# Hybrid encoder layer with state-space scan, attention and squared-ReLU MLP

A Trainium2 kernel in Tile, and a series of changes to it. Each change is traced through the code, then its result is given.

The kernel traces the layer as a list of quanta: input projections, eight scan groups with attention between them, an output mix, and an MLP in four parts. The large matmuls split their fp32 operands into a high and a low F32R part and take three products, as in `mm3`. The mix and the second MLP matrix go through `fold`, a seven-product block scheme whose weight sums `T1` to `T4` are first built in DRAM by copies and accumulating DMAs. Tile supplies every semaphore and slot. `Planner` simulates the trace under data and slot-reuse edges (`pre`) and order edges (`turn`), and `chain` then fixes the instruction order on each engine.

## The inputs

The reference program's inputs, by name, type and shape:

~~~text
x: float32 [1, 512, 1024]
pre_mix_norm: float32 [1, 1024]
w_in: float32 [1, 1024, 9792]
b_gate: float32 [1, 2048]
conv_w: float32 [1, 5, 1, 4096]
conv_b: float32 [1, 4096]
dt_bias: float32 [1, 2, 32]
a_log: float32 [1, 2, 32]
d_skip: float32 [1, 32]
ssd_norm: float32 [1, 2048]
w_ssd_out: float32 [1, 2048, 1024]
attn_sink: float32 [1, 16]
rel_bias_table: float32 [32, 16]
w_attn_out: float32 [1, 1024, 1024]
w_o: float32 [1, 1024, 1024]
post_mix_norm: float32 [1, 1024]
pre_mlp_norm: float32 [1, 1024]
w_mlp_in: float32 [1, 1024, 4096]
w_mlp_out: float32 [1, 4096, 1024]
post_mlp_norm: float32 [1, 1024]
~~~

## The kernel

This version passes the check below. Parts that the changes do not touch are left out, as marked.

~~~python
import math
from collections import deque
from contextlib import ExitStack
import numpy as np
import concourse.bass as bass
import concourse.tile as tile
from concourse import mybir
F32 = mybir.dt.float32
F32R = mybir.dt.float32r
AF = mybir.ActivationFunctionType
ALU = mybir.AluOpType
AX = mybir.AxisListType
PSUM = bass.MemoryType.PSUM
DRAM = bass.MemoryType.DRAM
S, D = 512, 1024
NT = 4
EPS = 1e-6
NEG = -1.0e30
C_Z, C_X, C_B, C_C, C_DT = 0, 2048, 4096, 5120, 6144
C_Q, C_K, C_V, C_GS, C_GA = 6208, 7232, 7488, 7744, 8768
CHUNKS = (1, 0, 2, 3)
ORDER = "xxBCzz"
SLOTS, RAW, SPL, PP, AHEAD, SPARE = 67, 3, 3, 3, 4, 6
LO_MIX = "vp"
LO_DOWN = "p", "p", "p", "vp"
WARM = 13
LO_V = "pvpvpvpv"
SCAN = dict(load=3, weigh=(-2, -0.5), states=(0, 1), prep=(0, 1.5, 3, 4.5), outs=(2.5, 5.5), rms=9, finish=12,
            x_flip=2, b_flip=2)
LAST = dict(SCAN, prep=(0, 1, 3, 4), outs=(2.5, 5.5), rms=8, finish=10)
HEADS = dict(scores=0, flip=2, values=3.5)
FETCH = 2
BUCKET_STARTS = (1, 2, 3, 4, 5, 6, 7, 8, 12, 16, 23, 32, 46, 64, 91)
def host_constants():
    i = np.arange(128)
    cst = np.zeros((128, 512), np.float32)
    cst[:, 0:128] = i[:, None] == i[None, :]
    cst[:, 128:256] = i[:, None] <= i[None, :]
    cst[:, 256:384] = i[:, None] >= i[None, :]
    cst[:, 384:512] = 1.0
    rel = np.arange(512) - 255
    bucket = np.searchsorted(np.array(BUCKET_STARTS), np.abs(rel), side="right")
    bucket = np.where(rel > 0, bucket + 16, bucket)
    hot = np.zeros((33, 512), np.float32)
    hot[bucket, np.arange(512)] = 1.0
    hot[32] = np.abs(rel) > 128
    return cst, hot
class Slots:
    def __init__(self, pool, n, tags):
        self.pool, self.free, self.slot, self.n, self.tags = pool, deque(range(n)), {}, 0, tags
    def get(self, name, shape=(128, 512), dtype=F32):
        s = self.free.popleft()
        self.n += 1
        t = self.pool.tile(list(shape), dtype, tag=f"s{s}", name=f"{name}_{self.n}", bufs=1)
        self.tags[t.tensor.name] = f"s{s}", 1
        self.slot[id(t)] = (s, t)
        return t
    def put(self, *tiles):
        for t in tiles:
            self.free.append(self.slot.pop(id(t))[0])
class Planner:
    HOLD = 4000
    OVERLAP = {"ACT": 95, "DVE": 78, "POOL": 37, "PE": 0, "SP": 0}
    AFTER = {"ACT": 35, "DVE": 34, "POOL": 80, "PE": 53, "SP": 60}
    def __init__(self, instructions, tags, held=()):
        names = {"PE": "PE", "DVE": "DVE", "Activation": "ACT", "Pool": "POOL", "SP": "SP"}
        self.ins = [i for i in instructions if type(i).__name__ != "BassTilePoolBoundary"]
        self.eng = [names[str(i.engine).split(".")[-1]] for i in self.ins]
        self.tags = tags
        self.depend()
        last = None
        for n, i in enumerate(self.ins):
            if self.eng[n] == "PE":
                last = n
            elif i.name in held:
                self.turn[n].add(last)
                self.next[last].append(n)
        self.cost = [self.duration(n) for n in range(len(self.ins))]
        self.kind = [self.matmul_kind(n) if e == "PE" else None for n, e in enumerate(self.eng)]
    def matmul_kind(self, n):
        i = self.ins[n]
        outs, ins = self.operands(i.outs), self.operands(i.ins)
        return ins[0].dtype == F32R, i.tile_size[1] == 64 and outs[0].ap[0][1] == 64
    @staticmethod
    def change(a, b):
        t = 0 if a is None or a[1] == b[1] else 190 if b[1] else 147
        return t + (87 if a is not None and b[0] and not a[0] else 0)
    def next_matmul(self, some, ready, t, kind):
        now = sorted(n for n in some if ready[n] <= t)
        first = now[0]
        if kind is None or self.kind[first] == kind:
            return first
        same = [n for n in now if self.kind[n] == kind]
        if not kind[0]:
            other = [n for n in now if not self.kind[n][0]]
            return (same or other or now)[0]
        return same[0] if same and min(ready[n] for n in now if self.kind[n] != kind) > t - self.HOLD else first
    @staticmethod
    def operands(aps):
        return [b for a in aps if (b := getattr(a, "bass_ap", None)) is not None]
    @staticmethod
    def region(ap):
        dims = [list(d) for d in ap.ap]
        step = dims[0][0]
        if step == 0 or ap.tensor.name.startswith(("brow", "csT", "csE", "rrow")):
            lo = ap.offset
            hi = lo + sum(s * (n - 1) for s, n in dims)
            return 0, 1, ((1 << (hi - lo + 1)) - 1) << lo
        p0, f0 = divmod(ap.offset, step)
        at = [f0]
        for s, n in dims[1:]:
            at = [a + s * k for a in at for k in range(n)] if s not in (1, -1) or len(at) > 1 else at
            if s in (1, -1) and len(at) == 1 and len(dims) == 2:
                a = at[0] if s == 1 else at[0] - n + 1
                return p0, p0 + dims[0][1], ((1 << n) - 1) << a
            if s in (1, -1) and len(at) == 1:
                at = [at[0] + s * k for k in range(n)]
        m = 0
        for a in at:
            m |= 1 << a
        return p0, p0 + dims[0][1], m
    def depend(self):
        self.pre = [set() for _ in self.ins]
        live, users, ring, seen, first, base, behind = {}, {}, {}, {}, {}, {}, {}
        self.turn = [set() for _ in self.ins]
        for n, i in enumerate(self.ins):
            for write, aps in ((False, i.ins), (True, i.outs)):
                for ap in self.operands(aps):
                    name = ap.tensor.name
                    if name.startswith(("in_", "out_")):
                        continue
                    if name not in users:
                        users[name], live[name] = set(), []
                        if name in self.tags:
                            tag, bufs = self.tags[name]
                            held = ring.setdefault(tag, [])
                            held.append(name)
                            if len(held) > 1:
                                behind[name] = first[held[-2]]
                            first[name] = n
                            if len(held) > bufs:
                                base[name] = users[held[-1 - bufs]]
                                live.pop(held[-1 - bufs])
                    if write and name in behind:
                        self.turn[n].add(behind[name])
                    key = (name, ap.offset, tuple(map(tuple, ap.ap)))
                    if key not in seen:
                        seen[key] = self.region(ap)
                    p0, p1, m = seen[key]
                    kept = []
                    psum = name.startswith(("ps_", "pp_"))
                    for u, w, q0, q1, k in live[name]:
                        hit = q0 < p1 and p0 < q1 and k & m
                        if u != n and (hit and (w or write) or psum):
                            self.pre[n].add(u)
                        if not (u != n and (psum or write and hit and p0 <= q0 and q1 <= p1 and k & ~m == 0)):
                            kept.append((u, w, q0, q1, k))
                    if name in base and not any(u in self.pre[n] for u, *_ in live[name]):
                        self.pre[n] |= base[name]
                    kept.append((n, write, p0, p1, m))
                    live[name] = kept
                    users[name].add(n)
        self.post, self.next = [[] for _ in self.ins], [[] for _ in self.ins]
        for n, p in enumerate(self.pre):
            p.discard(n)
            self.turn[n] -= p
            self.turn[n].discard(n)
            for u in p:
                self.post[u].append(n)
            for u in self.turn[n]:
                self.next[u].append(n)
    def duration(self, n):
        i, e = self.ins[n], self.eng[n]
        outs, ins = self.operands(i.outs), self.operands(i.ins)
        size = lambda ap: math.prod(d[1] for d in list(ap.ap)[1:])
        w = max([size(a) for a in outs + ins])
        psum = any(a.tensor.name.startswith(("ps_", "pp_")) for a in outs + ins)
        kind = type(i).__name__
        if e == "PE":
            w = size(outs[0])
            if ins[0].dtype == F32R:
                return 13.5 + w / 2.4, False
            c = (2.2 + w / 1.2) if i.is_transpose else (4.4 + w / 0.6)
            return (c / 2 if i.tile_size[1] == 64 and outs[0].ap[0][1] == 64 else c), False
        if e == "SP":
            return (600 if list(outs[0].ap)[0][1] == 64 else 375), False
        wide = sum(1 for a in ins if size(a) == w and w > 1)
        columns = sum(1 for a in ins if size(a) == 1 and w > 1)
        if e == "ACT" and "DMA" in kind:
            return 400, False
        if e == "ACT":
            c = (170 if psum else 205) + 0.82 * w + (175 if len(outs) > 1 else 0)
            return c + (85 if columns else 0) * (w < 512 or columns > 1), False
        if e == "POOL":
            if "DMA" in kind:
                return 1200, False
            if "pow" in str(getattr(i, "op", "")):
                return (1020 if w > 1 else 545), True
            return (190 if w <= 4 else 180 + 2.15 * w), bool(ins)
        if wide >= 2:
            return 158 + 1.04 * w + (45 if columns else 0), not psum
        if kind == "InstTensorScalarPtr" and not psum:
            return 220 + 0.51 * w, True
        return 150 + 1.04 * w, False
    def deadlines(self):
        at, t = {}, 0.0
        for n, e in enumerate(self.eng):
            if e == "PE":
                at[n] = t
                t += self.cost[n][0]
        late = [0.0] * len(self.ins)
        for n in reversed(range(len(self.ins))):
            e, c = self.eng[n], self.cost[n][0]
            if e == "PE":
                late[n] = at[n]
                continue
            c += 4000 if "DMA" in type(self.ins[n]).__name__ else 0
            late[n] = min([late[s] - self.AFTER[self.eng[s]] for s in self.post[n]] + [t + 5000.0]) - c
        return late
    COLD, LEAD, TAIL = 5600, 1000, 1300
    def transfer(self, n):
        dst, src = self.operands(self.ins[n].outs)[0], self.operands(self.ins[n].ins)[0]
        size = 4 * math.prod(d[1] for d in dst.ap)
        rows = {"rrow": 70, "csT": 120, "csE": 100, "in_w_in": 270, "in_w_mlp_in": 270, "in_w_ssd_out": 270, "in_w_attn_out": 270}
        return size / rows.get(src.tensor.name.rsplit("_", 1)[0].rstrip("01234567") if src.tensor.name.startswith(("cs", "rrow")) else src.tensor.name, 100 if size < 2 ** 17 else 310)
    def plan(self, wait=0.3):
        late = self.deadlines()
        left = [len(p) + len(q) for p, q in zip(self.pre, self.turn)]
        ready = [0.0] * len(self.ins)
        avail = {e: [] for e in self.OVERLAP}
        key = [n if self.eng[n] == "PE" else late[n] for n in range(len(self.ins))]
        for n, k in enumerate(left):
            if not k:
                avail[self.eng[n]].append(n)
        free = dict.fromkeys(self.OVERLAP, 0.0)
        port = {"DVE": 0.0, "POOL": 0.0}
        queue, kind, landed = 0.0, None, []
        order, self.when = {e: [] for e in self.OVERLAP}, {}
        for _ in self.ins:
            best = None
            for e, some in avail.items():
                if some:
                    t = max(free[e], min(ready[n] for n in some))
                    if best is None or t < best[0]:
                        best = t, e
            t, e = best
            some = avail[e]
            if e == "PE":
                n = self.next_matmul(some, ready, t, kind)
            else:
                n = min((n for n in some if ready[n] <= t), key=lambda n: (key[n], n))
# ... lines 252 to 254 left out
            some.remove(n)
            order[e].append(n)
            t = self.when[n] = max(t, ready[n])
            c, locks = self.cost[n]
            c *= 2 if e == "PE" and t < self.COLD else 1
            end = t + c
            if e == "SP":
                queue = max(queue, t + self.LEAD) + self.transfer(n)
                free[e], end = end, queue + self.TAIL
                landed.append(end)
                if len(landed) >= 8:
                    free[e] = max(free[e], sorted(landed)[-8])
            elif e == "POOL" and "DMA" in type(self.ins[n]).__name__:
                queue = max(queue, end + self.LEAD) + 2 * self.transfer(n)
                free[e], end = end, queue + self.TAIL
            elif e == "PE":
                end += self.change(kind, self.kind[n])
                kind = self.kind[n]
                free[e], end = end, end + 160
            else:
                if locks:
                    other = "POOL" if e == "DVE" else "DVE"
                    end += max(0.0, port[other] - t - 145)
                    port[e] = end
                free[e] = end - self.OVERLAP[e]
                end += 2500 if "DMA" in type(self.ins[n]).__name__ else 0
            for s in self.post[n]:
                same = self.eng[s] == e == "PE"
                ready[s] = max(ready[s], free[e] if same else end + self.AFTER[self.eng[s]])
                left[s] -= 1
                if not left[s]:
                    avail[self.eng[s]].append(s)
            for s in self.next[n]:
                ready[s] = max(ready[s], t)
                left[s] -= 1
                if not left[s]:
# ... lines 291 to 293 left out
class Quantum:
    def __init__(self, chunks, run, release=None):
        self.chunks, self.run = chunks, run
        self.release = len(chunks) if release is None else release
class Trunk:
    def __init__(self, ctx, tc, ins, out, dbg=None):
# ... lines 300 to 303 left out
        pool = lambda name, **kw: ctx.enter_context(tc.tile_pool(name=name, bufs=1, **kw))
# ... lines 305 to 315 left out
    def name(self, s):
        self.n += 1
        return f"{s}_{self.n}"
    def show(self, key, ap):
        if key in self.dbg:
            self.nc.sync.dma_start(self.dbg[key], ap)
    def bank(self, tag, shape=(128, 512)):
        bufs = {"pp": PP, "ps": 8 - PP}[tag]
        t = self.pm.tile([128, 512], F32, tag=tag, name=self.name(tag), bufs=bufs)
        self.tags[t.tensor.name] = tag, bufs
        return t
    def const(self, name, shape, dtype=F32):
        return self.cp.tile(list(shape), dtype, tag=name, name=name)
    def tmp(self, tag, shape, bufs=2, dtype=F32):
        t = self.cp.tile(list(shape), dtype, tag=tag, name=self.name(tag), bufs=bufs)
        self.tags[t.tensor.name] = tag, bufs
        return t
    def bcast_row(self, dst, dram, n, off=0):
        src = bass.AP(tensor=dram.tensor, offset=dram.offset + off, ap=[[0, 128], [1, n]])
        self.nc.sync.dma_start(dst, src)
    def rsqrt_mean(self, out, ssq, n, eps=EPS):
# ... lines 337 to 342 left out
        nc.gpsimd.tensor_tensor(out, out, self.mhalf[:, 0:1].to_broadcast([128, w]), op=ALU.pow)
    def mm(self, out, lhsT, rhs, start, stop, more=False):
        self.nc.tensor.matmul(out, lhsT, rhs, start=start, stop=stop, skip_group_check=more)
    def tr(self, out, src):
        n = src.shape[0]
        self.nc.tensor.transpose(out, src, self.ident[:n, :n])
    def mm3(self, ps, a, b, first, last, more=False):
        self.mm(ps, a[0], b[0], first, False, more)
        self.mm(ps, a[0], b[1], False, False, more)
        self.mm(ps, a[1], b[0], False, last, more)
    def split(self, hi, lo, src, scale=None):
        nc = self.nc
        if scale is None:
            nc.scalar.copy(hi, src)
            nc.vector.tensor_tensor(lo, src, hi.bitcast(F32), op=ALU.subtract)
        else:
            nc.scalar.activation(hi, src, AF.Copy, scale=scale)
            nc.vector.scalar_tensor_tensor(lo, src, scale, hi.bitcast(F32), op0=ALU.mult, op1=ALU.subtract)
    def split_by(self, hi, lo, src, g):
        self.nc.scalar.activation(hi, src, AF.Copy, scale=g)
        self.nc.vector.scalar_tensor_tensor(lo, src, g, hi.bitcast(F32), op0=ALU.mult, op1=ALU.subtract)
    def at(self, q, fn):
        self.acts.setdefault(max(q, self.now), []).append(fn)
    def later(self, d, fn):
        self.at(self.now + 1 + d, fn)
    def add(self, *quanta):
        self.quanta.extend(quanta)
    def weight_parts(self):
        hi = self.wp.tile([128, 1024], F32R, tag="wh", name=self.name("wh"), bufs=SPL)
        self.tags[hi.tensor.name] = "wh", SPL
        lo = self.wp.tile([128, 1024], F32R, tag="wl", name=self.name("wl"), bufs=SPL)
        self.tags[lo.tensor.name] = "wl", SPL
        return hi, lo
    def chunk_raw(self, i):
# ... lines 377 to 380 left out
        raw = self.wp.tile([128, 1024], F32, tag="wr", name=self.name("wr"), bufs=RAW)
# ... lines 382 to 384 left out
    def chunk_split(self, i):
# ... lines 386 to 391 left out
        hi = self.wp.tile([128, 1024], F32R, tag="wh", name=self.name("wh"), bufs=SPL)
# ... lines 393 to 400 left out
        lo = self.wp.tile([128, 1024], F32R, tag="wl", name=self.name("wl"), bufs=SPL)
# ... lines 402 to 424 left out
    def chain(self):
        plan = Planner(self.nc.cur_bb.bb.instructions, self.tags, self.late)
        info = mybir.DependencyInfo(mybir.DependencyClass.NoSync, mybir.DependencyReason.DATA)
        for order in plan.plan().values():
            for a, b in zip(order, order[1:]):
                self.tc.add_manual_dep(plan.ins[b], plan.ins[a].name, info, reason="planned order")
    def emit(self, q):
        while q in self.acts:
            for fn in self.acts.pop(q):
                fn()
    def run_quanta(self):
# ... lines 436 to 448 left out
        self.chain()
    def cm(self, w, c, act, done, eng="pppp"):
        nk = w.shape[0] // 128
        chunks = [(w[k0 * 128:(k0 + 8) * 128, c:c + 128].rearrange("(k p) n -> p k n", p=128), 8, 128, eng)
# ... lines 453 to 463 left out
    def start(self):
# ... lines 465 to 483 left out
        def load_x(t):
            self.x0[t] = [get("x") for _ in range(2)]
            for j in range(2):
                nc.sync.dma_start(self.x0[t][j], self.d_x[0, t * 128:(t + 1) * 128, j * 512:(j + 1) * 512])
        def load_v(k0, k1):
            w = self.wp.tile([128, 1024], F32, tag="wr", name=self.name("wr"), bufs=RAW)
# ... lines 490 to 540 left out
    def later_constants(self):
        cst = self.const("cst", [128, 384])
        self.U, self.L, self.ones = (cst[:, i * 128:(i + 1) * 128] for i in range(3))
        self.UL = cst[:, :256].rearrange("p (d s) -> p d s", d=2)
        self.nc.sync.dma_start(cst, self.d_cst[:, 128:])
# ... lines 546 to 563 left out
    def norm_rows(self, name):
        g = [self.slots.get(name) for _ in range(2)]
        for j in range(2):
            self.bcast_row(g[j], self.__dict__["d_" + name], 512, j * 512)
        return g
# ... lines 569 to 591 left out
    def bias_rows(self):
# ... lines 593 to 602 left out
        self.brow = self.dp.tile([16, 512], F32, name="brow")
# ... lines 604 to 607 left out
    def v_quantum(self, some, after):
        nc = self.nc
        def run(_):
            ps = [self.bank("ps" if t else "pp") for t in some]
            for lowest in (False, True):
                for t, p in zip(some, ps):
                    tok = slice(t * 128, (t + 1) * 128)
                    for a, b in ((0, 1),) if lowest else ((0, 0), (1, 0)):
                        if (t, a, b) == (some[0], 1, 0):
                            for u in after:
                                self.norm_x(u)
                        for k in range(8):
                            self.mm(p[:, :320], self.h[k][a][:, tok], self.wv[k][b], a + b + k == 0, b == 1 and k == 7)
            for t, p in zip(some, ps):
                if t % 2 == 0:
                    self.V.append(self.slots.get("V", (128, 2, 256)))
                nc.scalar.copy(self.V[t // 2][:, t % 2], p[:, :256])
                nc.vector.tensor_tensor(self.dtv[:, t], p[:, 256:320], self.dt_bias[:, 0], op=ALU.add)
            if t == 3:
                for a in self.wv:
                    self.slots.put(*a)
                self.dt_math()
        return Quantum([], run)
    def dt_math(self):
# ... lines 632 to 670 left out
        def rows():
# ... lines 672 to 677 left out
            self.csT = self.dp.tile([64, 512], F32, name="csT")
            self.csE = self.dp.tile([64, 512], F32, name="csE")
# ... lines 680 to 686 left out
    def kv_quanta(self):
        nc = self.nc
        get = self.slots.get
        self.KH, self.KL, self.V = [], [], []
        def k_done(ps):
            for j in range(2):
                a = slice(j * 64, j * 64 + 64)
                b = slice(64 - j * 64, 128 - j * 64)
                KH, KL = get("KH", dtype=F32R), get("KL", dtype=F32R)
                nc.scalar.copy(KH[a], ps[a])
                nc.vector.tensor_tensor(KL[a], ps[a], KH[a].bitcast(F32), op=ALU.subtract)
                nc.scalar.copy(KH[b], ps[a])
                nc.scalar.copy(KL[b], KL[a].bitcast(F32))
                self.KH.append(KH)
                self.KL.append(KL)
        hh = lambda: self.h
        return [self.cm(self.d_w_in, C_K + 128 * i, hh, k_done) for i in range(2)]
    def backward(self, ap):
        return ap.rearrange("p (n t) -> p n t", t=128)[:, :, ::-1]
    def q_quantum(self, i):
        nc = self.nc
        blocks = lambda ap: ap.rearrange("p (n t) -> p n t", t=128)
        def done(ps):
            for u in range(2):
                a = slice(u * 64, u * 64 + 64)
                b = slice(64 - u * 64, 128 - u * 64)
                q = self.slots.get("Q", dtype=F32R)
                self.Q[2 * i + u] = q
                back = self.backward(ps[a])
                nc.scalar.activation(blocks(q[a]), back, AF.Copy, scale=0.125)
                nc.vector.scalar_tensor_tensor(blocks(q[b]), back, 0.125, blocks(q[a]).bitcast(F32), op0=ALU.mult, op1=ALU.subtract)
        return self.cm(self.d_w_in, C_Q + 128 * i, lambda: self.h, done)
    def attn_bias(self, h):
        bt = self.bt[h] = self.slots.get("bt", (128, 384))
        base = self.brow[h:h + 1]
        self.nc.sync.dma_start(bt, bass.AP(tensor=base.tensor, offset=base.offset, ap=[[1, 128], [1, 384]]))
    def attn_scores(self, h):
# ... lines 724 to 727 left out
        P = []
# ... lines 729 to 763 left out
    def attn_values(self, k):
        T = [self.T.pop(2 * k + u) for u in range(2)]
# ... lines 766 to 783 left out
    def gate_quantum(self, m, dst):
        def done(ps):
            t = dst[m] = self.slots.get("gate")
            self.nc.scalar.activation(t, ps, AF.Tanh, bias=self.gbias(m), scale=0.5)
# ... lines 788 to 790 left out
    def spill(self, m):
        t = self.gate.pop(m)
        self.nc.sync.dma_start(self.gd[(m - 8) * 128:(m - 7) * 128], t)
        self.slots.put(t)
    def fetch(self, m):
        t = self.gate[m] = self.slots.get("gate")
        self.nc.sync.dma_start(t, self.gd[(m - 8) * 128:(m - 7) * 128])
    def attn_out_quantum(self, m):
        def done(ps):
            t = self.gate[8 + m]
            self.nc.vector.scalar_tensor_tensor(t, t, 1.0, ps, op0=ALU.add, op1=ALU.mult)
# ... lines 802 to 806 left out
    def conv(self, u, ps, b):
        nc = self.nc
        nc.scalar.activation(u, ps, AF.Identity, scale=self.wtap(2, b), bias=self.cbias(b))
        for t in (0, 1, 3, 4):
            d = t - 2
            a, e = max(0, -d), S - max(0, d)
            nc.vector.scalar_tensor_tensor(u[:, a:e], ps[:, a + d:e + d], self.wtap(t, b), u[:, a:e],
                                           op0=ALU.mult, op1=ALU.add)
    def silu2(self, out, half, scale=1.0):
        th = self.slots.get("th")
        self.nc.scalar.activation(th, half, AF.Tanh, scale=scale)
        self.nc.vector.scalar_tensor_tensor(out, th, 1.0, half, op0=ALU.add, op1=ALU.mult)
        self.slots.put(th)
    def ssd_quanta(self, g):
# ... lines 821 to 839 left out
        def x_done(i):
            def done(ps):
                u = get("u")
                self.conv(u, ps, 2 * g + i)
# ... lines 844 to 854 left out
        def bc_done(key, blk):
            def done(ps):
                u = get(key)
                self.conv(u, ps, blk)
# ... lines 859 to 863 left out
        def z_done(i):
            def done(ps):
                if i == 0:
                    st["z"] = [get("z", (128, 2, 2, 128)) for _ in range(2)]
# ... lines 868 to 882 left out
    def ssd_steps(self, g):
# ... lines 884 to 892 left out
        ch, ps = [{} for _ in range(4)], {}
        def weigh(cs):
            st.setdefault("xd", {})
            for c in cs:
# ... lines 897 to 967 left out
        def outs(j):
            def run():
# ... lines 970 to 972 left out
                for c in cs:
                    yo = yos[c] = self.bank("ps").rearrange("p (d i t) -> p d i t", d=2, i=2)
                    for d in dirs[3 - c]:
                        for i in range(2):
                            S = st["enter"][c][:, d * 256 + i * 128:d * 256 + (i + 1) * 128]
# ... lines 978 to 986 left out
                for c in cs:
                    dd = slice(dirs[3 - c][0], dirs[3 - c][-1] + 1)
                    E = ch[c]["E"]
# ... lines 990 to 1010 left out
        def rms():
# ... lines 1012 to 1017 left out
            row = self.dp.tile([2, 512], F32, name=f"rrow{g}")
# ... lines 1019 to 1086 left out
    def wide(self):
        t = []
        for i in range(4):
            a = self.sp.tile([128, 4, 512], F32R, tag=f"b{i}", name=self.name("b"), bufs=1)
# ... lines 1091 to 1093 left out
    def twin(self, name):
        return self.slots.get(name + "h", dtype=F32R), self.slots.get(name + "l", dtype=F32R)
    @staticmethod
    def halves(p):
        return tuple(x[:, :256] for x in p), tuple(x[:, 256:] for x in p)
# ... lines 1099 to 1125 left out
        def part(k0, k1, c, n):
            return w[k0 * 128:k1 * 128, c:c + n].rearrange("(k p) n -> p k n", p=128), k1 - k0, n, "p"
# ... lines 1128 to 1143 left out
    def reload_x1(self):
        for t in range(NT):
            for j in range(2):
                x1 = self.x1[t][j] = self.slots.get("x1")
                self.nc.sync.dma_start(x1, self.x1d[t * 128:(t + 1) * 128, j * 512:(j + 1) * 512])
    def load_x(self):
        self.x1d = self.dp.tile([512, 1024], F32, name="x1d")
# ... lines 1151 to 1155 left out
        self.x2 = {}
        for t in range(NT):
            self.x2[t] = [self.slots.get("x2") for _ in range(2)]
            for a, b in zip(self.x2[t], self.x1[t]):
                self.nc.scalar.activation(a, b, AF.Copy, scale=self.rst0[:, t:t + 1])
    def held_back(self, fn):
        n = len(self.nc.cur_bb.bb.instructions)
        fn()
        self.late |= {i.name for i in self.nc.cur_bb.bb.instructions[n:]}
    def sums_in_dram(self, name, src, q, pace):
        nc = self.nc
        t = {f"T{i}": self.dp.tile([512, 512], F32, name=f"{name}t{i}") for i in range(1, 5)}
        def copy(a, b):
            return lambda: nc.sync.dma_start(t[a], src(*b) if type(b) is tuple else t[b])
        def plus(a, b):
            return lambda: nc.gpsimd.dma_start(t[a], src(*b), accum_op=ALU.add)
        steps = [copy("T1", (0, 0)), plus("T1", (0, 1)), copy("T3", (0, 1)), plus("T3", (1, 1)),
                 copy("T2", "T1"), plus("T2", (1, 1)), copy("T4", "T2"), plus("T4", (1, 0))]
        for i, fn in enumerate(steps):
            self.at(q + pace * i, lambda fn=fn: self.held_back(fn))
        return t
    def mix_quanta(self):
        steps = [("A11", "B11", "X", [(0, 0)]), ("A12", "B21", "Z", [(0, 0)]), ("S2", "T2", "X", [(0, 1)]), ("S1", "T1", "Y", [(1, 1)]),
                 ("S4", "B22", "Y", [(0, 1)]), ("S3", "T3", "X", [(1, 1)]), ("A22", "T4", "X", [(1, 0)])]
        acc, left = {}, {(t, j): 0 if t > 1 and j == 0 else 1 for t in range(4) for j in range(2)}
        def src(i, j, k):
            r0 = (4 * i + k) * 128
            return self.d_w_o[0, r0:r0 + 128, j * 512:(j + 1) * 512]
        def done(t, j, ps, _, minus):
            if (t, j) not in acc:
                acc[t, j] = self.slots.get("h2")
                if minus:
                    self.nc.scalar.activation(acc[t, j], ps, AF.Copy, scale=-1.0)
                else:
                    self.nc.scalar.copy(acc[t, j], ps)
            else:
                left[t, j] -= 1
                self.nc.vector.tensor_tensor(acc[t, j], acc[t, j], ps, op=ALU.subtract if minus else ALU.add)
            if all((t, i) in acc and left[t, i] == 0 for i in range(2)):
                self.mix_done(t, [acc[t, i] for i in range(2)])
        return self.fold([(s, False) for s in steps], src, self.mf, self.mheld, done, LO_MIX, dict(X="pp", Y="ps", Z="ps"), self.wot)
# ... lines 1197 to 1231 left out
    def flip_h2(self, t2):
        nc = self.nc
        if t2 == 0:
            self.h2 = self.wide()[1]
        tok = slice(t2 * 256, (t2 + 1) * 256)
        for k in range(0, 8, 2):
            ps = self.bank("ps")
            for i in range(2):
                for t in range(2):
                    cols = slice(((k + i) % 4) * 128, ((k + i) % 4 + 1) * 128)
                    self.tr(ps[:, i * 256 + t * 128:i * 256 + (t + 1) * 128], self.h2t[2 * t2 + t][k // 4][:, cols])
            for i in range(2):
                hi, lo = self.h2[k + i]
                self.split_by(hi[:, tok], lo[:, tok], ps[:, i * 256:(i + 1) * 256], self.g3(k + i))
        for t in range(2 * t2, 2 * t2 + 2):
            self.slots.put(*self.h2t[t])
    def up_done(self, ps, i):
        nc = self.nc
        part, i = divmod(i, 8)
        r = self.slots.get("r")
        nc.scalar.activation(r, ps, AF.Relu)
        parts = [(ps, slice(0, 512))] if i % 2 else [(ps, slice(0, 256)), (r, slice(256, 512))]
        for dst, tok in parts:
            nc.vector.scalar_tensor_tensor(dst[:, tok], ps[:, tok], 0.0, r[:, tok], op0=ALU.max, op1=ALU.mult)
        self.pair.extend(dst[:, tok] for dst, tok in parts)
        if i % 2 == 0:
            self.pair.append(r)
            return
        self.combine(part, i // 2)
        self.slots.put(r)
    def combine(self, part, k):
        nc = self.nc
        get, put = self.slots.get, self.slots.put
        a11, a21, r, b = self.pair
        self.pair = []
        lo, hi = slice(0, 256), slice(256, 512)
        tt = nc.vector.tensor_tensor
        s, t = get("fs"), get("ft")
        fa, fs, ft = [(get("fh", dtype=F32R), get("fl", dtype=F32R)) for _ in range(3)]
        c = get("fc", dtype=F32R)
        A11, S2, S3 = [tuple(x[:, lo] for x in p) for p in (fa, fs, ft)]
        A12, S1, S4 = [tuple(x[:, hi] for x in p) for p in (fa, fs, ft)]
        A22 = c[:, lo], c[:, hi]
        self.split(*A11, a11)
        self.split(*A12, b[:, lo])
        self.split(*A22, b[:, hi])
        tt(s[:, hi], a21, b[:, hi], op=ALU.subtract)
        tt(s[:, lo], s[:, hi], a11, op=ALU.subtract)
        tt(t[:, lo], a11, a21, op=ALU.subtract)
        put(r)
        tt(t[:, hi], b[:, lo], s[:, lo], op=ALU.add)
        self.split(*fs, s)
        self.split(*ft, t)
        put(s, t)
        self.f.setdefault((part, k), {}).update({"A11": A11, "A12": A12, "A22": A22, "S1": S1, "S2": S2, "S3": S3, "S4": S4})
        self.held[part].append({"A12": fa, "S1": fs, "S4": ft, "A22": (c,)})
    @staticmethod
    def block(i):
        part, n = divmod(i, 8)
        return 8 * part + n // 2 + 4 * (n % 2)
    def up_quantum(self, i):
        return self.cm(self.d_w_mlp_in[0], self.block(i) * 128, lambda: self.h2, lambda ps: self.up_done(ps, i))
    def up_halves(self, n):
        w = self.d_w_mlp_in[0]
        chunks = [(w[:, m * 128:(m + 1) * 128].rearrange("(k p) n -> p k n", p=128), 8, 128, "vvpp")
                  for m in map(self.block, range(n))]
        held, banks = [], []
        def product(m, t2):
            wh, wl = held[m]
            tok = slice(t2 * 256, (t2 + 1) * 256)
            for k in range(8):
                hi, lo = self.h2[k]
                self.mm3(banks[m][:, tok], (wh[:, k], wl[:, k]), (hi[:, tok], lo[:, tok]), k == 0, k == 7)
        def first(parts):
            held.extend(parts)
            for m in range(n):
                banks.append(self.bank("pp" if m < 2 else "ps"))
                product(m, 0)
        def second(m):
            def run(_):
                product(m, 1)
                self.up_done(banks[m], m)
            return run
        return [Quantum(chunks, first, 0)] + [Quantum([], second(m), 1) for m in range(n)]
    def fold(self, steps, src, ops, held, done, lo, tags, staged):
        nc = self.nc
        get, put = self.slots.get, self.slots.put
        raw, banks, turn = {}, {}, [0]
        def chunk(n, c):
            ks = 2 * c, 2 * c + 1
            def loads():
                for k in ks:
                    raw[n, k] = get("wd")
                    nc.sync.dma_start(raw[n, k], staged[n][k * 128:(k + 1) * 128] if n[0] == "T" else
                                      src(int(n[1]) - 1, int(n[2]) - 1, k))
            def make(ring):
                made = []
                if ring:
                    both = self.weight_parts()
                for i, k in enumerate(ks):
                    w = raw.pop((n, k))
                    hi, low = [x[:, i * 512:(i + 1) * 512] for x in both] if ring else self.twin("w")
                    nc.scalar.copy(hi, w)
                    e = lo[turn[0] % len(lo)]
                    turn[0] += 1
                    for q in [slice(0, 512)] if e == "v" else [slice(0, 256), slice(256, 512)]:
                        (nc.vector if e == "v" else nc.gpsimd).tensor_tensor(low[:, q], w[:, q], hi[:, q].bitcast(F32), op=ALU.subtract)
                    put(w)
                    made.append((hi, low))
                return made, () if ring else [x for p in made for x in p]
            return loads, make
        def product(a, b, bank, after, last):
            def run(parts):
                first = bank not in banks
                if first:
                    banks[bank] = [self.bank(tags[bank]) for _ in range(2)]
                for u in range(2):
                    tok = slice(u * 128, (u + 1) * 128)
                    for c in [slice(0, 512)] if not last or u == 0 else [slice(0, 256), slice(256, 512)]:
                        for k in range(4):
                            hi, low = ops[k][a]
                            wh, wl = parts[k // 2][0][k % 2]
                            self.mm3(banks[bank][u][:, c], (hi[:, tok], low[:, tok]), (wh[:, c], wl[:, c]),
                                     first and k == 0, k == 3, not first)
                        for t, j in after:
                            done(2 * t + u, j, banks[bank][u], c, bank == "Y")
                for f in held + [{a: part[1]} for part in parts]:
                    put(*f.pop(a, ()))
            return Quantum([chunk(b, c) for c in range(2)], run)
        return [product(*step, last and n == 6) for n, (step, last) in enumerate(steps)]
    def down_quanta(self, part):
# ... lines 1363 to 1365 left out
        def src(i, j, k):
            r0 = (8 * part + 4 * i + k) * 128
            return self.d_w_mlp_out[0, r0:r0 + 128, j * 512:(j + 1) * 512]
        left = {(t, j): 1 if t > 1 and j == 0 else 2 for t in range(4) for j in range(2)}
        def done(t, j, ps, c, minus):
            if (t, j) not in self.acc:
                self.acc[t, j] = self.slots.get("acc")
# ... lines 1373 to 1410 left out
    def build(self):
# ... lines 1412 to 1414 left out
        self.pair, self.ag, self.pieces = [], {}, {}
        self.held = {p: [] for p in range(4)}
        self.f = {(p, k): {} for p in range(4) for k in range(4)}
        n = lambda: len(self.quanta)
        self.gd = self.dp.tile([1024, 512], F32, name="gd")
        self.at(3, self.bias_rows)
        self.at(4, self.vectors)
        self.at(6, self.scan_constants)
        half = lambda w, r0: lambda i, j: w[0, r0 + i * 512:r0 + (i + 1) * 512, j * 512:(j + 1) * 512]
        down_sums = lambda p, *at: self.sums_in_dram(f"dn{p}", half(self.d_w_mlp_out, 1024 * p), *at)
        self.wot = self.sums_in_dram("wo", half(self.d_w_o, 0), 10, 2.5)
        self.dnt = {0: down_sums(0, 30, 2.5)}
        kv = self.kv_quanta()
        self.add(self.v_quantum((0, 1), (2,)), self.v_quantum((2,), (3,)), self.v_quantum((3,), ()), *kv)
        self.add(self.q_quantum(0), self.q_quantum(1))
        ga = [self.gate_quantum(8 + i, self.gate) for i in range(8)]
        q = [self.q_quantum(i) if i > 1 else None for i in range(8)]
        ao = [self.attn_out_quantum(m) for m in range(8)]
        fill = {-1: [q[2], q[3], ga[0]], 0: [q[4], q[5], ga[1], ga[2]], 1: [q[6], q[7], ga[3], ga[4]], 2: ga[5:]}
        for g in range(-1, 8):
            q0 = n()
# ... lines 1436 to 1448 left out
                m = n() - q0
                self.place_ssd(g, lambda i, q0=q0, m=m: q0 + (min(i, m + 2) if g == 7 else round(i * m / 4) / 2 if 0 <= i <= 8 else m + i - 8 if i > 8 else i))
        c0 = n()
        self.at(c0, lambda: self.split_y(0, 14))
        self.add(*self.ssd_out_quanta())
        self.at(n() + 1, self.load_x)
        self.add(*self.mix_quanta())
        self.at(n() - 0.5, lambda: self.flip_h2(0))
        self.at(n() + 1, lambda: self.flip_h2(1))
        self.dnt.update({1: down_sums(1, n(), 1.5), 2: down_sums(2, n() + 14, 2), 3: down_sums(3, n() + 30, 2)})
        self.add(*self.up_halves(SPL))
        self.add(*[self.up_quantum(i) for i in range(SPL, 8)])
        for part in range(4):
            down = self.down_quanta(part)
            if part == 3:
                self.at(n() + 1, self.reload_x1)
            for i in range(8):
                self.add(*down[i:i + 1], *([self.up_quantum(8 * part + 8 + i)] if part < 3 else []))
        for m in range(8):
# ... lines 1468 to 1471 left out
        self.run_quanta()
def hybrid_encoder_kernel(ctx, tc, ins, out, dbg=None):
    Trunk(ctx, tc, ins, out, dbg).build()
_INS = ["x", "pre_mix_norm", "w_in", "b_gate", "conv_w", "conv_b", "dt_bias", "a_log", "d_skip", "ssd_norm",
        "w_ssd_out", "attn_sink", "rel_bias_table", "w_attn_out", "w_o", "post_mix_norm", "pre_mlp_norm",
        "w_mlp_in", "w_mlp_out", "post_mlp_norm"]
def kernel(**inputs):
# ... lines 1479 to 1484 left out
    for name, a in list(given.items()) + [("cst", cst), ("hot", hot)]:
        arrays[f"in_{name}"] = a
        args[name] = nc.dram_tensor(f"in_{name}", a.shape, mybir.dt.from_np(a.dtype), kind="ExternalInput").ap()
    out = nc.dram_tensor("out_0", (1, S, D), F32, kind="ExternalOutput").ap()
# ... lines 1489 to 1493 left out
~~~

## The check

Each version is built for the chip and then run in the instruction-level simulator with its race detector on. The run must end, and the outputs must be finite and agree with the reference within bounds. A version can fail by a data race (a PSUM bank conflict among them), a semaphore race, a deadlock, NaN or inf, wrong values, a read of memory that it has not written, or a refusal by the build. The simulator fills memory that was never written with NaN and refuses most reads of bytes that still belong to an earlier tile. Tile gives a tile its slot at its first write; tiles of one tag take their slots in the order in which the code first writes them, while other ready work may be reordered; a deadlock over slots is found when the kernel is built.

## Change 1, to the kernel above

~~~diff
--- before.py
+++ after.py
@@ -1275,11 +1275,11 @@
         self.split(*A11, a11)
         self.split(*A12, b[:, lo])
         self.split(*A22, b[:, hi])
-        tt(s[:, hi], a21, b[:, hi], op=ALU.subtract)
+        tt(s[:, hi], b[:, hi], a21, op=ALU.add)
         tt(s[:, lo], s[:, hi], a11, op=ALU.subtract)
         tt(t[:, lo], a11, a21, op=ALU.subtract)
         put(r)
-        tt(t[:, hi], b[:, lo], s[:, lo], op=ALU.add)
+        tt(t[:, hi], b[:, lo], s[:, lo], op=ALU.subtract)
         self.split(*fs, s)
         self.split(*ft, t)
         put(s, t)
@@ -1313,10 +1313,33 @@
                 self.up_done(banks[m], m)
             return run
         return [Quantum(chunks, first, 0)] + [Quantum([], second(m), 1) for m in range(n)]
-    def fold(self, steps, src, ops, held, done, lo, tags, staged):
+    def fold(self, steps, src, ops, held, done, lo, tags, staged=None):
         nc = self.nc
         get, put = self.slots.get, self.slots.put
         raw, banks, turn = {}, {}, [0]
+        uses = {"B11": ["B11"], "T2": ["B22", "B12", "B11"], "T1": ["B22", "B11"], "T4": ["B21", "B11"], "T3": ["B12"],
+                "B22": ["B22"], "B21": ["B21"]}
+        if staged:
+            uses = {n: [n] for n in uses}
+        order = [s[1] for s, _ in steps]
+        at = lambda x: [i for i, n in enumerate(order) if x in uses[n]]
+        need = {n: [x for x in uses[n] if order[at(x)[0]] == n] for n in order}
+        over = {n: tuple(x for x in uses[n] if order[at(x)[-1]] == n) for n in order}
+        sub = lambda c, a, b: nc.vector.tensor_tensor(c, a, b, op=ALU.subtract)
+        add = lambda c, a, b: nc.vector.tensor_tensor(c, a, b, op=ALU.add)
+        def operand(n, k):
+            r = lambda x: raw[x, k]
+            free = over[n]
+            if staged:
+                return r(n), free
+            if n == "T2":
+                sub(r("B12"), r("B22"), r("B12"))
+                add(r("B11"), r("B12"), r("B11"))
+            if n in ("T1", "T4"):
+                raw[n, k] = get("wt")
+                sub(raw[n, k], *((r("B22"), r("B11")) if n == "T1" else (r("B21"), r("B11"))))
+                free += n,
+            return r({"T2": "B11", "T3": "B12"}.get(n, n)), free
         def chunk(n, c):
             ks = 2 * c, 2 * c + 1
             def loads():
~~~

`combine` forms S1 by addition and S4 by subtraction, and `fold` gains an optional `staged`, operand-use tables and an `operand` helper. Two things are to be checked: whether the signs of `S1`, `S2`, `S3` and `S4` agree with the `T1` to `T4` sums and with what `done` adds or subtracts, and whether the new tables in `fold` evaluate for every step while `chunk` still loads the staged operands.

`up_done` hands `combine` a11 and a21 from one hidden block and `b` from the block of the next call, so A12 is `b[:, lo]` and A22 is `b[:, hi]`. The diff makes S1 = A21 + A22, S2 = S1 - A11, S3 = A11 - A21 and S4 = A12 - S2. `sums_in_dram` is untouched and only adds: T1 = B11 + B12, T3 = B12 + B22, T2 = T1 + B22, T4 = T2 + B21.

In the pairing that `steps` lists in `mix_quanta`, which the `left` counts of `down_quanta` fit, bank X ends as A11·B11 + S2·T2 + S3·T3 + A22·T4 and goes to block (1, 0). With S2 = A21 - A22 - A11 everything cancels except A21·B11 + A22·B21, the wanted product. S2 is now larger by 2·A22, so the block gains 2·A22·T2. Only bank `"Y"` passes a true `minus`, so nothing takes this term out.

The tables do evaluate: with `staged` given, `uses` maps each of the seven names to itself. `operand` is never called, and `loads` still reads `staged[n]` for every T. The MLP is therefore computed to the end with mismatched signs.

Verdict: it gives wrong values.

Result: the version gave wrong values.

~~~text
output 0 (1, 512, 1024): relative error 6.425e-01 (under 2e-2 is asked for); farthest at (0, 45, 958): 5.0938720703125 for -0.7850960493087769
~~~

## Change 2, to the kernel above

~~~diff
--- before.py
+++ after.py
@@ -1422,8 +1422,8 @@
         self.at(6, self.scan_constants)
         half = lambda w, r0: lambda i, j: w[0, r0 + i * 512:r0 + (i + 1) * 512, j * 512:(j + 1) * 512]
         down_sums = lambda p, *at: self.sums_in_dram(f"dn{p}", half(self.d_w_mlp_out, 1024 * p), *at)
-        self.wot = self.sums_in_dram("wo", half(self.d_w_o, 0), 10, 2.5)
-        self.dnt = {0: down_sums(0, 30, 2.5)}
+        self.wot = self.sums_in_dram("wo", half(self.d_w_o, 0), 12, 3)
+        self.dnt = {0: down_sums(0, 36, 3)}
         kv = self.kv_quanta()
         self.add(self.v_quantum((0, 1), (2,)), self.v_quantum((2,), (3,)), self.v_quantum((3,), ()), *kv)
         self.add(self.q_quantum(0), self.q_quantum(1))
~~~

The sums in DRAM for `wo` and for `dn0` start at quanta 12 and 36 instead of 10 and 30, with steps three apart. Two things are to be checked: whether every step is traced before the `fold` loads that read `self.wot` and `self.dnt[0]`, and whether each copy and accumulate on a `T` tile still waits for the earlier write of that tile.

`self.at(q + pace * i, ...)` registers eight steps a set, so `wo` is traced at quanta 12, 15, up to 33, and `dn0` at 36 up to 57. Seven quanta precede the group loop, `ORDER` gives eight groups six projections each, and `fill` holds fourteen more: at least 69 quanta before the mix, with `ssd_out_quanta` not yet counted. Seven mix and nine up quanta then precede the first down fold, so both sets are traced well over 20 quanta ahead of the products that read them.

Within a set the trace runs copy T1, plus T1, copy T3, plus T3, copy T2 from T1, plus T2, copy T4 from T2, plus T4. After a tile's first copy, each access of it overlaps what an earlier DMA wrote, so `depend` puts that DMA in `pre`, and Tile makes the later DMA wait for its semaphore.

The moved DMAs alter planned times, yet `plan` takes only instructions whose `left` is zero. Every write to a ring tile that has a predecessor is ordered behind the previous tile's first instruction, by `turn` unless `pre` already does it, and `base` adds the users of the tile `bufs` back. The planned sequence itself thus satisfies slot order, and `chain` takes each engine's order from that one sequence.

Verdict: it passes the check.

Result: the version passed the check.

## Change 3, to the kernel above

~~~diff
--- before.py
+++ after.py
@@ -192,8 +192,6 @@
             c = (170 if psum else 205) + 0.82 * w + (175 if len(outs) > 1 else 0)
             return c + (85 if columns else 0) * (w < 512 or columns > 1), False
         if e == "POOL":
-            if "DMA" in kind:
-                return 1200, False
             if "pow" in str(getattr(i, "op", "")):
                 return (1020 if w > 1 else 545), True
             return (190 if w <= 4 else 180 + 2.15 * w), bool(ins)
@@ -217,12 +215,12 @@
             c += 4000 if "DMA" in type(self.ins[n]).__name__ else 0
             late[n] = min([late[s] - self.AFTER[self.eng[s]] for s in self.post[n]] + [t + 5000.0]) - c
         return late
-    COLD, LEAD, TAIL = 5600, 1000, 1300
+    COLD, LEAD, TAIL = 5300, 1000, 1300
     def transfer(self, n):
         dst, src = self.operands(self.ins[n].outs)[0], self.operands(self.ins[n].ins)[0]
         size = 4 * math.prod(d[1] for d in dst.ap)
-        rows = {"rrow": 70, "csT": 120, "csE": 100, "in_w_in": 270, "in_w_mlp_in": 270, "in_w_ssd_out": 270, "in_w_attn_out": 270}
-        return size / rows.get(src.tensor.name.rsplit("_", 1)[0].rstrip("01234567") if src.tensor.name.startswith(("cs", "rrow")) else src.tensor.name, 100 if size < 2 ** 17 else 310)
+        rows = {"csT": 120, "csE": 100, "in_w_in": 270, "in_w_mlp_in": 270, "in_w_ssd_out": 270, "in_w_attn_out": 270}
+        return size / rows.get(src.tensor.name.rsplit("_", 1)[0] if src.tensor.name.startswith("cs") else src.tensor.name, 100 if size < 2 ** 17 else 310)
     def plan(self, wait=0.3):
         late = self.deadlines()
         left = [len(p) + len(q) for p, q in zip(self.pre, self.turn)]
@@ -264,9 +262,6 @@
                 landed.append(end)
                 if len(landed) >= 8:
                     free[e] = max(free[e], sorted(landed)[-8])
-            elif e == "POOL" and "DMA" in type(self.ins[n]).__name__:
-                queue = max(queue, end + self.LEAD) + 2 * self.transfer(n)
-                free[e], end = end, queue + self.TAIL
             elif e == "PE":
                 end += self.change(kind, self.kind[n])
                 kind = self.kind[n]
~~~

The planner drops its special costs and queue handling for Pool DMAs and the `rrow` transfer rate, and shortens `COLD`. Two things are to be checked: whether every order that `plan` can produce from the new times still respects the `pre` and `turn` edges that slot order needs, and whether `duration`, `transfer` and the general branch of `plan` accept the accumulating DMAs and the `rrow` reads.

`left` starts as `len(p) + len(q)` over `pre` and `turn`, and an instruction enters `avail` only when it reaches zero. The deleted lines touch `cost`, `queue`, `free` and `end`, which choose among available instructions and never skip an edge. Every write to a ring tile that has a predecessor is still behind the previous tile's first instruction, in `turn` or already in `pre`, and `base` still puts the users of the tile `bufs` back into `pre`. So the order of selection writes each tag's tiles in code order with a slot free each time. The per-engine chains are pieces of that one sequence, and no circle can close.

An accumulating DMA now reaches `180 + 2.15 * w`; with 512 elements a row that is about 1281, and `bool(ins)` is a valid lock flag. In `plan` it takes the last branch, where `port` has both keys and the `"DMA"` test adds 2500. In the printed lines `transfer` is now called only for SP; an `rrow` name misses `rows` and gets the default 100 or 310. Data waits come from Tile's semaphores: the manual edges are `NoSync`, and planned times enter no instruction.

Verdict: it passes the check.

Result: the version passed the check.
